# A change to a kernel

A Trainium2 kernel in Tile. Each change is traced through the code before it is run; then its result is given, and at the end why.

## The inputs

From the reference program:

~~~python
D_MODEL = 1024
BATCH = 1
SEQ = 1024
DEPTH = 1
D_CONV_BR = D_MODEL
CONV_A_WIDTH = 3
SSM_EXPAND = 2
D_SSM = SSM_EXPAND * D_MODEL
SSM_HEAD_DIM = 64
SSM_HEADS = D_SSM // SSM_HEAD_DIM
SSM_GROUPS = 4
HEADS_PER_GROUP = SSM_HEADS // SSM_GROUPS
SSM_STATE = 128
SSM_CONV_WIDTH = 4
SSM_CHUNK = 128
D_XBC = D_SSM + 2 * SSM_GROUPS * SSM_STATE
SPLIT_SIZES = (
    D_CONV_BR,
    D_CONV_BR,
    D_CONV_BR,
    D_CONV_BR,
    D_SSM,
    D_XBC,
    SSM_HEADS,
    D_MODEL,
    D_MODEL,
)
N_IN = sum(SPLIT_SIZES)
DEEPNORM_ALPHA = (2 * DEPTH) ** 0.25
DEEPNORM_BETA = (8 * DEPTH) ** -0.25
LN_EPS = 1e-5
RMS_EPS = 1e-5
DT_MIN = 1e-3
DT_MAX = 1e-1
A_INIT_MIN = 1.0
A_INIT_MAX = 16.0
kernel_name = "hybrid_shortconv_ssd_gated_merge_deepnorm"
_drawn_inputs = setup_inputs
def setup_inputs(seed: int = 0) -> dict:
    key = jax.random.key(seed)
    ks = jax.random.split(key, 20)
    f32 = jnp.float32
    nrm = lambda k, shape, s: jax.random.normal(k, shape, f32) * s
    x = jax.random.normal(ks[0], (BATCH, SEQ, D_MODEL), f32)
    ln_in_g = 1.0 + nrm(ks[1], (D_MODEL,), 0.02)
    ln_in_b = nrm(ks[2], (D_MODEL,), 0.02)
    w_in = nrm(ks[3], (DEPTH, D_MODEL, N_IN), D_MODEL ** -0.5)
    conv_a_w = nrm(ks[4], (DEPTH, CONV_A_WIDTH, D_CONV_BR), CONV_A_WIDTH ** -0.5)
    w_a_out = nrm(ks[5], (DEPTH, D_CONV_BR, D_MODEL), DEEPNORM_BETA * D_CONV_BR ** -0.5)
    conv_s_w = nrm(ks[6], (DEPTH, SSM_CONV_WIDTH, D_XBC), SSM_CONV_WIDTH ** -0.5)
    conv_s_b = nrm(ks[7], (DEPTH, D_XBC), 0.01)
    u = jax.random.uniform(ks[8], (DEPTH, SSM_HEADS), f32)
    dt0 = jnp.exp(u * (math.log(DT_MAX) - math.log(DT_MIN)) + math.log(DT_MIN))
    dt_bias = dt0 + jnp.log(-jnp.expm1(-dt0))
    a_log = jnp.log(jax.random.uniform(ks[9], (DEPTH, SSM_HEADS), f32, A_INIT_MIN, A_INIT_MAX))
    d_skip = 1.0 + nrm(ks[10], (DEPTH, SSM_HEADS), 0.1)
    norm_s_g = 1.0 + nrm(ks[11], (DEPTH, D_SSM), 0.02)
    w_s_out = nrm(ks[12], (DEPTH, D_SSM, D_MODEL), DEEPNORM_BETA * D_SSM ** -0.5)
    w_o = nrm(ks[13], (DEPTH, D_MODEL, D_MODEL), DEEPNORM_BETA * D_MODEL ** -0.5)
    ln_g = 1.0 + nrm(ks[14], (DEPTH, D_MODEL), 0.02)
    ln_b = nrm(ks[15], (DEPTH, D_MODEL), 0.02)
    return {"x": x, "ln_in_g": ln_in_g, "ln_in_b": ln_in_b, "w_in": w_in,
            "conv_a_w": conv_a_w, "w_a_out": w_a_out, "conv_s_w": conv_s_w, "conv_s_b": conv_s_b,
            "dt_bias": dt_bias, "a_log": a_log, "d_skip": d_skip, "norm_s_g": norm_s_g,
            "w_s_out": w_s_out, "w_o": w_o, "ln_g": ln_g, "ln_b": ln_b}
def setup_inputs(seed=0):
    import zlib
    import numpy as np
    out = dict(_drawn_inputs(seed))
    spreads = {}
    factors = {'conv_s_b': 8.0, 'd_skip': 4.519, 'norm_s_g': 8.0, 'ln_g': 2.878, 'ln_b': 2.865}
    for name, (base, spread) in spreads.items():
        noise = np.random.default_rng([zlib.crc32(name.encode()), seed]).standard_normal(out[name].shape)
        drawn = base * np.exp(spread * noise) if base else spread * noise
        out[name] = __import__('jax').numpy.asarray(drawn.astype(out[name].dtype))
    for name, factor in factors.items():
        out[name] = (out[name] * factor).astype(out[name].dtype)
    return out
~~~

## The kernel

This version passes the check below. Parts that the changes do not touch are left out, as marked.

~~~python
from contextlib import ExitStack
import concourse.bass as bass
import concourse.tile as tile
from concourse import mybir
from concourse._compat import with_exitstack
F32 = mybir.dt.float32
F32R = mybir.dt.float32r
AF = mybir.ActivationFunctionType
ALU = mybir.AluOpType
PSUM = bass.MemoryType.PSUM
P = 128
L = 1024
D = 1024
KT = D // P
HALF = 512
NCH = 8
H = 32
G = 4
HD = 64
HG = 4
ALPHA = 2.0 ** 0.25
EPS = 1e-5
T_U, T_B, T_C, T_ZA, T_ZS, T_X, T_BM, T_CM, T_GA, T_GS = 0, 8, 16, 24, 32, 48, 64, 68, 72, 80
C_CW, C_CB, C_CA, C_LG, C_LB, C_NG, C_D = 0, 96, 120, 144, 152, 160, 176
@with_exitstack
def trunk_kernel(ctx: ExitStack, tc: tile.TileContext, x, w_in, w_dt, w_a, w_s, w_o, par, con,
                 dt_bias, a_log, ln_in_g, ln_in_b, ln_g, ln_b, out):
    nc = tc.nc
# ... lines 29 to 35 stand in the diff
    ecum_d = tc.dram_tile([H, L], F32, name="ecum_d")
    ssq_d = [tc.dram_tile([1, L], F32, name=f"ssq_d{g}") for g in range(G)]
    rst_d = [tc.dram_tile([1, L], F32, name=f"rst_d{g}") for g in range(G)]
    cst = ctx.enter_context(tc.tile_pool(name="cst", bufs=1))
    con_t = cst.tile([P, 512], F32, name="con_t")
    ident, upper, slow, ones = (con_t[:, i * P:(i + 1) * P] for i in range(4))
    par_t = cst.tile([P, 192], F32, name="par_t")
    def pc(col):
        return par_t[:, col:col + 1]
    eps_t = cst.tile([P, 1], F32, name="eps_t")
    V.memset(eps_t, EPS)
    mv_t = cst.tile([P, NCH, 2], F32, name="mv_t")
    rs_t = cst.tile([P, NCH], F32, name="rs_t")
    nb_t = cst.tile([P, NCH], F32, name="nb_t")
# ... lines 50 to 53 left out
    def rsqrt(pool, r, v, n, tag):
        ve = pool.tile([P, n], F32, tag=tag + "a", name=tag + "a")
        q = pool.tile([P, n], F32, tag=tag + "b", name=tag + "b")
        S.activation(q, v, AF.Sqrt, bias=eps_t, scale=1.0)
        V.tensor_scalar(ve, v, EPS, -0.5, ALU.add, ALU.mult)
        V.reciprocal(r, q)
        if n == 1:
            V.scalar_tensor_tensor(q, r, ve, r, ALU.mult, ALU.mult)
        else:
            V.tensor_tensor(q, r, r, ALU.mult)
            V.tensor_tensor(q, q, ve, ALU.mult)
        V.scalar_tensor_tensor(r, q, 1.5, r, ALU.add, ALU.mult)
    def finish_stats(pool, st, mv, rs, nb, tag):
        V.bn_aggr(mv, st)
        rsqrt(pool, rs, mv[:, 1:2], 1, tag)
        V.scalar_tensor_tensor(nb, mv[:, 0:1], -1.0, rs, ALU.mult, ALU.mult)
    def sub_split(lo, full, hi, eng):
        return eng.tensor_tensor(lo, full, hi.bitcast(F32), ALU.subtract)
# ... lines 72 to 74 left out
    def pin(keep):
        traced, new = nc.cur_bb.bb.instructions, []
        for ins in reversed(traced):
            if ins is seen[0]:
                break
            new.append(ins)
        seen[0] = traced[-1]
        for ins in reversed(new if keep else []):
            if ins.engine in behind:
                tc.add_manual_dep(ins, behind[ins.engine].name,
                                  mybir.DependencyInfo(mybir.DependencyClass.NoSync, mybir.DependencyReason.DATA),
                                  reason="pin")
            behind[ins.engine] = ins
    hp = tc.alloc_tile_pool(name="hp", bufs=1, side="right", reuse_waits="tile")
    ap = ctx.enter_context(tc.tile_pool(name="A", bufs=1, reuse_waits="tile"))
    pa = ctx.enter_context(tc.tile_pool(name="PA", bufs=1, space=PSUM, reuse_waits="tile"))
    est = tc.alloc_tile_pool(name="E", bufs=1, reuse_waits="tile")
    def unit(i, name):
# ... lines 93 to 100 stand in the diff
        return ap.tile([P, HALF], F32, tag="raw", name=name, bufs=8)
    def bank(tag, name):
        return pa.tile([P, HALF], F32, tag=tag, name=name, bufs={"U": 2, "yy": 2}.get(tag, 1))
    B = {}
    PLACE = {"t2": 0, "t1": 1, "t3": 2, "t4": 3}
    def b_unit(n, k):
        i = 4 * k + PLACE[n] if n in PLACE else 16 + 4 * ("b11", "b21", "b22").index(n) + k
        B[n, k] = unit(i, f"{n}_{k}")
# ... lines 109 to 118 stand in the diff
        return ("cv", T_X + 2 * i, T_X + 2 * i + 1)
    def zp(i):
        return ("zs", T_ZS + 2 * i, T_ZS + 2 * i + 1)
    conv_pairs = [(("uc", T_U + i, T_C + i), ("bz", T_B + i, T_ZA + i)) for i in range(KT)]
    gates = [("ga", T_GA + 2 * i, T_GA + 2 * i + 1) for i in range(4)]
    gates += [("gs", T_GS + 2 * i, T_GS + 2 * i + 1) for i in range(4)]
    EARLY = 3
    pairs = [zp(0), zp(1), gates[0], ("cv", T_BM, T_CM), xp(0), xp(1)]
    group_at = {0: len(pairs) - 1}
    for g in range(1, G):
        pairs += [("cv", T_BM + g, T_CM + g), *conv_pairs[2 * g - 2], xp(2 * g), zp(2 * g), *conv_pairs[2 * g - 1],
                  xp(2 * g + 1), zp(2 * g + 1)]
        group_at[g] = len(pairs) - 1
    pairs += [gates[1], *conv_pairs[6], gates[2], gates[3], *conv_pairs[7], gates[4], gates[5], gates[6], gates[7]]
    NP = len(pairs)
    assert NP == 44
    items = [("p", p, j) for p in range(EARLY) for j in (1, 2)]
    items += [("p", p, j) for j in (3, 6, 5, 7, 4) for p in range(EARLY)]
    late = None
    for p in range(EARLY, NP):
        items += [("p", p, 1)] + ([late] if late else []) + [("p", p, j) for j in (2, 6, 5, 7, 4)]
# ... lines 140 to 146 stand in the diff
        if n >= len(items) or items[n][:2] in raws or items[n] in raws:
            return
        kind, i, j = items[n]
        if kind == "p":
            blocks = {}
            for w in ("a11", "a12", "a21", "a22"):
                k0 = (int(w[2]) - 1) * HALF
                r = est.tile([P, HALF], F32, name=f"e{i}_{w}") if i < 2 else rawt(f"raw{i}_{w}")
                SP.dma_start(r, w_in[pairs[i][int(w[1])], :, k0:k0 + HALF])
                blocks[w] = r
            raws[kind, i] = blocks
        else:
            r = rawt(f"raw_{kind}{i}_{j}")
            SP.dma_start(r, w_a[i, :, j * HALF:(j + 1) * HALF] if kind == "a" else
                         w_s[4 * i + j // 2, :, j % 2 * HALF:(j % 2 + 1) * HALF])
            raws[items[n]] = r
    def combine(p):
# ... lines 164 to 166 left out
        s1, s2 = (est.tile([P, HALF], F32, name=f"e{n}_{p}") if p < 2 and n == "s1" else
                  r["a11"] if p < 2 else ap.tile([P, HALF], F32, tag=n, name=f"{n}_{p}") for n in ("s1", "s2"))
        Gp.tensor_tensor(s1, r["a21"], r["a22"], ALU.add)
        if p < 2:
            Gp.tensor_tensor(r["a21"], r["a11"], r["a21"], ALU.subtract)
            Gp.tensor_tensor(s2, s1, r["a11"], ALU.subtract)
        else:
            Gp.tensor_tensor(s2, s1, r["a11"], ALU.subtract)
            Gp.tensor_tensor(r["a21"], r["a11"], r["a21"], ALU.subtract)
        s1s[p] = {"s1": s1, "s3": r["a21"], "s2": s2}
    def combine_last(p):
# ... lines 178 to 180 left out
        Gp.tensor_tensor(a12, a12, s1s[p]["s2"], ALU.subtract)
        s1s[p]["s4"] = a12
    def source(n):
        kind, i, j = items[n]
        if kind != "p":
            return raws[items[n]]
# ... lines 187 to 194 left out
    def prep_hi(n, eng=None):
        if n >= len(items) or n in his:
            return
        fetch(n)
        src = source(n)
        kind, i, j = items[n]
        hi = his[n] = ap.tile([P, 4, P], F32R, tag="whi", name=f"whi{kind}{i}_{j}", bufs=LA + 1)
        if eng is None:
            S.activation(flat(hi), src, AF.Copy)
        else:
            eng.tensor_copy(flat(hi), src)
    def prep_lo(n):
        if n >= len(items) or n in ops:
            return None
        kind, i, j = items[n]
        lo = ap.tile([P, 4, P], F32R, tag="wlo", name=f"wlo{kind}{i}_{j}", bufs=LA)
        ops[n] = his[n], lo
        return sub_split(flat(lo), source(n), flat(his[n]), V)
    def prep(n, eng=None):
        prep_hi(n, eng)
        return prep_lo(n)
    xs = []
    for s in range(NCH):
        xt = full_unit(s, f"x{s}")
        SP.dma_start(xt, x[s * P:(s + 1) * P, :])
        xs.append(xt)
        if s == 3:
            SP.dma_start(con_t, con)
            SP.dma_start(par_t, par)
            wdt_raw = rawt("wdt_raw")[:, :KT * H].rearrange("p (k h) -> p k h", k=KT)
            SP.dma_start(wdt_raw, w_dt)
            fetch(0)
    db_t, al_t = (cdec_t.rearrange("p h c -> p (h c)")[:, i * H:(i + 1) * H] for i in range(2))
    SP.dma_start(db_t, dt_bias.partition_broadcast(P))
    SP.dma_start(al_t, a_log.partition_broadcast(P))
    wdt = est.tile([P, KT, 2 * H], F32R, name="wdt")
    warm = rawt("warm")
    dT = [rawt("dT0"), rawt("dT1")]
# ... lines 233 to 237 left out
    def q(eng, f):
        if eng in last:
            with tc.issue_after(last[eng].ins):
# ... lines 241 to 243 left out
        last[eng] = ins
        return ins
    lst = {}
    def stats(s, i):
        if i == 0:
            lst[s] = cst.tile([P, 2, 6], F32, tag="lst", name=f"lst{s}", bufs=2)
        q(V, lambda: V.bn_stats(lst[s][:, i, :], xs[s][:, i * HALF:(i + 1) * HALF]))
        if i == 1:
            q(V, lambda: V.bn_aggr(mv_t[:, s, :], lst[s]))
    def factors(s, between=lambda: None):
        ss = slice(s, s + 2)
        ve, r0 = (cst.tile([P, 2], F32, tag=f"ln{i}", name=f"ln{i}_{s}") for i in range(2))
        r = rs_t[:, ss]
        q(S, lambda: S.activation(r0, mv_t[:, ss, 1], AF.Sqrt, bias=eps_t, scale=1.0))
        q(V, lambda: V.tensor_scalar(ve, mv_t[:, ss, 1], EPS, -0.5, ALU.add, ALU.mult))
        between()
        q(V, lambda: V.reciprocal(r, r0))
        q(V, lambda: V.tensor_tensor(r0, r, r, ALU.mult))
        q(V, lambda: V.tensor_tensor(r0, r0, ve, ALU.mult))
        q(V, lambda: V.scalar_tensor_tensor(r, r0, 1.5, r, ALU.add, ALU.mult))
        q(V, lambda: V.scalar_tensor_tensor(nb_t[:, ss], mv_t[:, ss, 0], -1.0, r, ALU.mult, ALU.mult))
    def norm(s, eng):
        xt, r, nb = xs[s], rs_t[:, s:s + 1], nb_t[:, s:s + 1]
        if eng is V:
            q(V, lambda: V.tensor_scalar(xt, xt, r, nb, ALU.mult, ALU.add))
        else:
            q(S, lambda: S.activation(xt, xt, AF.Identity, bias=nb, scale=r))
    hf = [{}, {}]
    def evac(hf_i, k, ps):
        if k % 4 not in hf[hf_i]:
            hf[hf_i][k % 4] = full_unit(8 + 2 * (k % 4) + hf_i, f"hf{hf_i}{k % 4}")
        full = hf[hf_i][k % 4][:, k // 4 * HALF:(k // 4 + 1) * HALF]
        q(S, lambda: S.activation(full, ps, AF.Identity, bias=pc(C_LB + k), scale=pc(C_LG + k)))
        name = {(0, 0): "b11", (0, 1): "b21", (1, 1): "b22"}.get((hf_i, k // 4))
        if name:
            u = b_unit(name, k % 4)
            q(V, lambda: V.tensor_copy(u[:, 0, :], full))
            q(V, lambda: sub_split(u[:, 1, :], full, u[:, 0, :], V))
# ... lines 282 to 284 left out
    trs = [bank(t, f"tr0{i}") for i, t in enumerate(("U", "cx", "yy", "yy", "U", "c4", "tr", "st"))]
# ... lines 286 to 294 left out
    Gp.tensor_copy(wdt[:, :, 0:H], wdt_raw)
    Gp.tensor_tensor(wdt[:, :, H:], wdt_raw, wdt[:, :, 0:H].bitcast(F32), ALU.subtract)
    with tc.issue_after(last[V].ins):
        last[V] = prep(0, V)
    for s in (0, 1, 3, 2):
        for k in range(KT):
            PE.transpose(trs[k][:, s % 4 * P:(s % 4 + 1) * P], xs[s][:, k * P:(k + 1) * P], ident)
    for k in range(KT):
        evac(0, k, trs[k])
# ... lines 304 to 316 left out
    def second_half():
        order = (0, 4, 1, 5, 2, 6, 3, 7)
        trs = {k: bank(("c4", "tr", "st")[i % 3], f"tr1{k}") for i, k in enumerate(order)}
        for k in order:
            for s in (4, 5, 7, 6):
                PE.transpose(trs[k][:, s % 4 * P:(s % 4 + 1) * P], xs[s][:, k * P:(k + 1) * P], ident)
            evac(1, k, trs[k])
    def quarter_sums():
        for k in range(4):
            b11, b21 = hf[0][k][:, :HALF], hf[0][k][:, HALF:]
            b12, b22 = hf[1][k][:, :HALF], hf[1][k][:, HALF:]
            tt = cv(f"t12_{k}"), cv(f"t34_{k}")
            t = {"t1": tt[0][:, :HALF], "t2": tt[0][:, HALF:], "t3": tt[1][:, :HALF], "t4": tt[1][:, HALF:]}
# ... lines 330 to 333 left out
            for n in ("t2", "t1", "t3", "t4"):
                u = b_unit(n, k)
                S.activation(u[:, 0, :], t[n], AF.Copy)
                sub_split(u[:, 1, :], t[n], u[:, 0, :], V)
    def dt_project(hf_i):
        dps = bank("c4", f"dps{hf_i}")
        steps = [(k, "b11") for k in range(4)] + ([(k, "t1") for k in range(4)] if hf_i else [])
        steps += [(k, "b22" if hf_i else "b21") for k in range(4, KT)]
        for i, (k, n) in enumerate(steps):
# ... lines 343 to 345 left out
        S.activation(dT[hf_i][:2 * H, :], dps[:2 * H, :], AF.Copy)
    w4 = []
    def dt_turn():
# ... lines 349 to 352 left out
        w4.append(cv("w4").rearrange("p (i h c) -> p i h c", i=4, h=H))
        v = w4[0][:, 0]
        S.activation(v, trd3[:, :, 0:H].rearrange("p c h -> p h c"), AF.Copy)
        V.tensor_tensor(v, v, trd3[:, :, H:].rearrange("p c h -> p h c"), ALU.add)
        V.tensor_tensor(v, v, db_t.unsqueeze(2).to_broadcast([P, H, NCH]), ALU.add)
    def dt_steps():
# ... lines 359 to 362 left out
        S.activation(e, e, AF.Exp, bias=0.0, scale=-1.0)
# ... lines 364 to 397 left out
        for i in range(2):
            rows = slice(i * 16, (i + 1) * 16)
            SP.dma_start(cum_d[rows, :].rearrange("h (c l) -> (h c) l", c=NCH), cT[:, i, :])
            SP.dma_start(ecum_d[rows, :].rearrange("h (c l) -> (h c) l", c=NCH), eT[:, i, :])
        yield
    kept, taken = {}, set()
    def take(p, o1, o2):
        kind, ta, tb = pairs[p]
        if kind == "uc":
            i = ta - T_U
            def scale():
                kept[i] = cv(f"acc{i}")
                S.activation(kept[i], o1, AF.Copy, scale=pc(C_CA + 3 * i + 2))
            def conv():
                acc = kept[i]
                for d in (1, 2):
                    V.scalar_tensor_tensor(acc[:, d:], o1[:, :L - d], pc(C_CA + 3 * i + 2 - d), acc[:, d:], ALU.mult, ALU.add)
            steps = [lambda: V.tensor_tensor(o1, o2, o1, ALU.mult), scale, conv]
        elif kind == "bz":
            i = ta - T_B
            def first():
                V.tensor_tensor(o1, o1, kept.pop(i), ALU.mult)
                S.activation(o2, o2, AF.Silu)
            steps = [first, lambda: V.tensor_tensor(o2, o2, o1, ALU.mult), lambda: SP.dma_start(ya_d[i], o2)]
        elif kind == "cv":
            o = {}
            def bias(t, r):
                j = t - T_X
                o[t] = cv(f"cv{t}")
                S.activation(o[t], r, AF.Identity, bias=pc(C_CB + j), scale=pc(C_CW + 4 * j + 3))
            def tap(t, r, d):
                c = C_CW + 4 * (t - T_X) + 3 - d
                V.scalar_tensor_tensor(o[t][:, d:], r[:, :L - d], pc(c), o[t][:, d:], ALU.mult, ALU.add)
# ... lines 431 to 434 left out
            steps = [lambda: bias(ta, o1), lambda: (tap(ta, o1, 1), bias(tb, o2)), lambda: tap(ta, o1, 2),
                     lambda: tap(ta, o1, 3), lambda: (tap(tb, o2, 1), close(ta)), lambda: tap(tb, o2, 2),
                     lambda: tap(tb, o2, 3), lambda: close(tb)]
        else:
            def gate(t, r):
                S.activation(r, r, AF.Silu if kind == "zs" else AF.Sigmoid)
                S.dma_start({"zs": lambda: zs_d[(t - T_ZS) // 4][:, (t - T_ZS) % 4, :], "ga": lambda: sga_d[t - T_GA],
                             "gs": lambda: sgs_d[t - T_GS]}[kind](), r)
            steps = [lambda: gate(ta, o1), lambda: gate(tb, o2)]
        steps[-1] = (lambda f: lambda: (f(), taken.add(p)))(steps[-1])
# ... lines 445 to 447 left out
        else:
            for d, f in enumerate(steps):
                later.setdefault(now[0] + d, []).append(f)
    later, now = {}, [0]
    sd = {}
    XT, ZS, BC, EM, YT, XD, XW, CB, BS, ST = ({} for _ in range(10))
    def srows(g, c):
        return slice(c * P, (c + 1) * P)
    def s_load(n):
        g, c = divmod(n, NCH)
        cs = srows(g, c)
        for i in range(2):
            EM[n, i] = sd["p"].tile([P, HG, P], F32, tag="em", name=f"em{n}_{i}", bufs=4)
            h0 = 8 * g + 4 * i
            SP.dma_start(EM[n, i], cum_d[h0:h0 + HG, cs].partition_broadcast(P))
        BC[n] = sd["p"].tile([P, 2, P], F32, tag="bc", name=f"bc{n}", bufs=2)
        SP.dma_start(BC[n], bc_d[g][:, :, cs])
    def s_load_x(n):
        g, c = divmod(n, NCH)
        XT[n] = sd["p"].tile([P, 4, P], F32, tag="x", name=f"xT{n}", bufs=2)
        SP.dma_start(XT[n], xg_d[g][:, :, srows(g, c)])
    def s_load_y(n):
        g, c = divmod(n, NCH)
        YT[n] = sd["p"].tile([P, 4, P], F32, tag="y", name=f"y{n}", bufs=2)
        if c > 0:
            for i in range(2):
                src = ecum_d[8 * g:8 * g + 8, srows(g, c)].rearrange("(t i) l -> i t l", i=2)[i]
                SP.dma_start(YT[n][i * HD:(i + 1) * HD], src.partition_broadcast(HD))
    def s_load_z(n):
        g, c = divmod(n, NCH)
        ZS[n] = sd["p"].tile([P, 4, P], F32, tag="z", name=f"z{n}", bufs=1)
        SP.dma_start(ZS[n], zs_d[g][:, :, srows(g, c)])
    def s_decay(n, i):
        g, c = divmod(n, NCH)
        em = EM[n, i]
        for h in range(HG):
            S.activation(em[:, h, :], em[:, h, :], AF.Relu, bias=cum_t[:, 8 * g + 4 * i + h, c:c + 1], scale=-1.0)
        for j in range(2 if i else 0):
            S.activation(EM[n, j], EM[n, j], AF.Exp, bias=0.0, scale=-1.0)
    def s_turn(n, i):
        g, c = divmod(n, NCH)
        ps = bank("tr", f"tr{n}_{i}")
# ... lines 490 to 492 left out
        if i == 0:
# ... lines 494 to 496 left out
            CB[n] = sd["p"].tile([P, P], F32, tag="cb", name=f"cb{n}", bufs=1)
            V.tensor_tensor(CB[n], ps[:, 384:512], upper, ALU.mult)
            if c < NCH - 1:
                BS[n] = sd["p"].tile([P, P], F32, tag="bs", name=f"bs{n}", bufs=2)
                S.activation(BS[n], ps[:, 256:384], AF.Copy)
        xd = sd["p"].tile([P, HG, HD], F32, tag="xd", name=f"xd{n}_{i}", bufs=2)
        V.tensor_tensor(xd, ps[:, 0:256].rearrange("p (h d) -> p h d", h=HG),
                        dt_t[:, hs, c].unsqueeze(2).to_broadcast([P, HG, HD]), ALU.mult)
        XD[n, i] = xd
    def s_mask(n):
        for i in range(2):
            V.tensor_tensor(EM[n, i], EM[n, i], CB[n].unsqueeze(1).to_broadcast([P, HG, P]), ALU.mult)
    def s_weigh(n):
        g, c = divmod(n, NCH)
        for i in range(2 if c < NCH - 1 else 0):
            hs = slice(8 * g + 4 * i, 8 * g + 4 * i + HG)
            xw = XW[n, i] = sd["p"].tile([P, HG, HD], F32, tag="xw", name=f"xw{n}_{i}", bufs=2)
            Gp.tensor_tensor(xw, XD[n, i], dte_t[:, hs, c].unsqueeze(2).to_broadcast([P, HG, HD]), ALU.mult)
    YA, YB, NS_ = {}, {}, {}
    def s_main(n):
        g, c = divmod(n, NCH)
# ... lines 518 to 528 left out
        if c < NCH - 1:
            st = bank("st", f"st{n}")
            for i in range(2):
                PE.matmul(st[:, i * 256:(i + 1) * 256], lhsT=BS[n], rhs=XW[n, i].rearrange("p h d -> p (h d)"),
                          start=True, stop=True)
            if c == 0:
                ST[g] = sd["p"].tile([P, HALF], F32, tag="S", name=f"S{g}", bufs=1)
                S.activation(ST[g], st, AF.Copy)
            else:
                s3 = ST[g].rearrange("p (h d) -> p h d", h=8)
                Gp.tensor_tensor(s3, s3, cdec_t[:, 8 * g:8 * g + 8, c].unsqueeze(2).to_broadcast([P, 8, HD]), ALU.mult)
                NS_[n] = st
    def s_state(n):
        if n in NS_:
            g = n // NCH
            V.tensor_tensor(ST[g], NS_[n], ST[g], ALU.add)
    def s_rows(n):
        g, c = divmod(n, NCH)
        y = YT[n].rearrange("p t l -> p (t l)")
        if c > 0:
            V.tensor_tensor(y, YB[n], y, ALU.mult)
            V.tensor_tensor(y, YA[n], y, ALU.add)
        else:
            S.activation(y, YA[n], AF.Copy)
    def s_gate(n):
        g, c = divmod(n, NCH)
        y = YT[n]
        for t in range(4):
            V.scalar_tensor_tensor(y[:, t, :], XT[n][:, t, :], pc(C_D + 4 * g + t), y[:, t, :], ALU.mult, ALU.add)
    def s_gate_z(n):
        V.tensor_tensor(YT[n], YT[n], ZS[n], ALU.mult)
    def s_square(n):
        S.activation(ZS[n], YT[n], AF.Square)
    def s_fold(n):
        z = ZS[n]
        Gp.tensor_tensor(z[:, 0:2, :], z[:, 0:2, :], z[:, 2:4, :], ALU.add)
        Gp.tensor_tensor(z[:, 0, :], z[:, 0, :], z[:, 1, :], ALU.add)
    def s_store(n):
        g, c = divmod(n, NCH)
        SP.dma_start(gat_d[g][:, :, srows(g, c)], YT[n])
    def s_sum(n):
        g, c = divmod(n, NCH)
        ps = bank("tr", f"trs{n}")
        PE.matmul(ps[0:1, 256:384], lhsT=ones[:, 0:1], rhs=ZS[n][:, 0, :], start=True, stop=True)
        row = sd["p"].tile([1, P], F32, tag="row", name=f"row{n}", bufs=1)
        S.activation(row, ps[0:1, 256:384], AF.Copy, scale=1.0 / 512.0)
# ... lines 575 to 577 left out
    def group_rstd(g):
        ms = cst.tile([P, NCH], F32, tag="ms", name=f"ms{g}")
        Gp.dma_start(ms, ssq_d[g].squeeze(0).rearrange("(p c) -> p c", c=NCH))
        r = cst.tile([P, NCH], F32, tag="rr", name=f"rr{g}")
        rsqrt(cst, r, ms, NCH, "rq")
        Gp.dma_start(rst_d[g].squeeze(0).rearrange("(p c) -> p c", c=NCH), r)
    NS = G * NCH
    micro = []
    def stage(*fs):
        fs = [f for f in fs if f[1] < NS]
        if fs:
            micro.append((max(f[1] for f in fs) // NCH, fs))
# ... lines 590 to 597 left out
        stage((s_main, n), (s_decay, n + 1, 0), (s_load_z, n))
        stage((s_rows, n), (s_decay, n + 1, 1), (s_load, n + 2))
        stage((s_gate, n))
        stage((s_turn, n + 1, 0), (s_gate_z, n), (s_load_y, n + 1))
        stage((s_turn, n + 1, 1), (s_square, n), (s_state, n), (s_load_x, n + 2))
        stage((s_mask, n + 1), (s_weigh, n + 1), (s_fold, n))
        stage((s_sum, n), (s_store, n))
    def start_post():
        sd["p"].release()
        xp_ = sd["x"] = tc.alloc_tile_pool(name="X", bufs=1, reuse_waits="tile")
        for k in range(KT):
# ... lines 609 to 639 stand in the diff
        return bank(("U", "cx", "yy", "tr", "U", "c4", "yy", "st")[n_bank[0] % 8], name)
    def mm3(ps, hi, lo, k, u, start, stop):
        PE.matmul(ps, lhsT=hi[:, k, :], rhs=u[:, 0, :], start=start, stop=False)
        PE.matmul(ps, lhsT=hi[:, k, :], rhs=u[:, 1, :], start=False, stop=False)
# ... lines 644 to 652 stand in the diff
                abank[hf_i] = pbank(f"p_wa{j}_{hf_i}")
            for k in range(4):
                mm3(abank[hf_i], hi, lo, k, Y["a", 4 * kh + k, hf_i], kh == 0 and k == 0, kh == 1 and k == 3)
        if kh == 1:
            banks = dict(abank)
            def gate():
                for hf_i in range(2):
# ... lines 660 to 749 stand in the diff
             (0, 4): "cx", (1, 4): "tr", (2, 4): "st"}
    def item_p(p, j, hi, lo):
        early = p < EARLY
        if j == 1:
            U[p] = bank(EBANK[p, 1] if early else "U", f"pU{p}")
            O[p] = [otile(f"oa{p}") if p != 2 else est.tile([P, L], F32, name="oa2"), None]
        if O[p][1] is None and (j == 7 or early and j == 5):
            O[p][1] = otile(f"ob{p}") if p != 2 else est.tile([P, L], F32, name="ob2")
        if j in (1, 6, 7):
            ps = U[p]
        elif early:
            ps = bank(EBANK[p, j], f"p{j}_{p}")
        elif j in (5, 3):
# ... lines 763 to 765 left out
        else:
            ps = bank("cx", f"p{j}_{p}")
        bn = PROD[j][1]
        for k in range(4):
            first = k == 0 and (early and j in (1, 2, 3, 4, 5) or j in (1, 2, 5, 4))
            u = B[bn, k]
            PE.matmul(ps, lhsT=hi[:, k, :], rhs=u[:, 0, :], start=first, stop=False, skip_group_check=True)
            PE.matmul(ps, lhsT=hi[:, k, :], rhs=u[:, 1, :], start=False, stop=False, skip_group_check=True)
            PE.matmul(ps, lhsT=lo[:, k, :], rhs=u[:, 0, :], start=False, stop=(k == 3), skip_group_check=True)
        oa, ob = O[p]
        oal, oah = oa[:, :HALF], oa[:, HALF:]
        if ob is not None:
            obl, obh = ob[:, :HALF], ob[:, HALF:]
        def add(out, psum, more):
            f = lambda: V.tensor_tensor(out, psum, more, ALU.add)
            if early:
                f()
            else:
                sums.setdefault(now[0] + 1, []).append(f)
        if j == 1:
            S.activation(oal, ps, AF.Copy)
        elif j == 2:
            add(oal, ps, oal)
        elif j == 4:
            add(obl, ps, obl)
            if early:
                take(p, *O.pop(p))
        elif early:
            if j == 3:
                S.activation(oah, ps, AF.Copy)
            elif j == 6:
                add(oah, ps, oah)
            elif j == 5:
                add(oah, ps, oah)
                S.activation(obh, ps, AF.Copy)
            else:
                add(obh, ps, obh)
                S.activation(obl, ps, AF.Copy)
        elif j == 6:
            S.activation(oah, ps, AF.Copy)
        elif j == 7:
            S.activation(obl, ps, AF.Copy)
            add(obh, C4[p], obl)
        elif j == 3:
            add(oah, ps, oah)
            sums[now[0] + 1].append(lambda: take(p, *O.pop(p)))
    sums = {}
    first_of = {}
    for n, it in enumerate(items):
        if it[0] == "p" and it[2] == 1:
            first_of[n] = it[1]
    START = 7 * EARLY
    dt_work, first_cv = None, -1
    for n, (kind, i, j) in enumerate(items):
        now[0] = n
# ... lines 821 to 834 left out
        hi, lo = ops.pop(n)
        ops[n] = None
        if kind == "p":
            item_p(i, j, hi, lo)
            if n == 2 * EARLY - 1:
                dt_project(0)
                second_half()
            if n == 3 * EARLY - 1:
                quarter_sums()
            if n == 4 * EARLY + 1:
                dt_project(1)
                dt_turn()
            if n == START - 1:
                est.release()
# ... lines 849 to 856 stand in the diff
            if next(dt_work, "done") == "done":
                dt_work = None
        for f in sums.pop(n, ()):
            f()
        for f in later.pop(n, ()):
            f()
        if kind == "p" and n >= START:
            if micro:
                if group_at[micro[0][0]] in taken:
                    for f, *a in micro.pop(0)[1]:
# ... lines 867 to 885 stand in the diff
        for k in range(KT):
            mh, ml = (M[k, s // 4][:, v, s % 4 * P:(s % 4 + 1) * P] for v in range(2))
            w = WO[k, lo // HALF]
            cols = slice(lo % HALF, lo % HALF + n)
            PE.matmul(ps, lhsT=mh, rhs=w[:, 0, cols], start=(k == 0), stop=False)
            PE.matmul(ps, lhsT=mh, rhs=w[:, 1, cols], start=False, stop=False)
            PE.matmul(ps, lhsT=ml, rhs=w[:, 0, cols], start=False, stop=(k == KT - 1))
        V.tensor_tensor(res[s][:, sl], ps, res[s][:, sl], ALU.add)
        V.bn_stats(st[s][:, i, :], res[s][:, sl])
    def norm_out(s, n):
        last_row = s == NCH - 1
        r = res[s]
        mv = cst.tile([P, 2], F32, tag="mv", name=f"mv{s}", bufs=2)
        rs, nb = (cst.tile([P, 1], F32, tag="w" + n_, name=f"{n_}{s}", bufs=2) for n_ in ("rs", "nb"))
        finish_stats(cst, st[s][:, :n, :], mv, rs, nb, "lo")
        cut = 832 if last_row else 0
        if last_row:
            V.scalar_tensor_tensor(r[:, :cut], r[:, :cut], mv[:, 0:1], lg[:, :cut], ALU.subtract, ALU.mult)
            V.scalar_tensor_tensor(r[:, :cut], r[:, :cut], rs, lb[:, :cut], ALU.mult, ALU.add)
            S.dma_start(out[s * P:(s + 1) * P, :cut], r[:, :cut])
        sl = slice(cut, D)
        S.activation(r[:, sl], r[:, sl], AF.Identity, bias=nb, scale=rs)
# ... lines 908 to 915 stand in the diff
        if s == 0:
            st[1] = cst.tile([P, 3, 6], F32, tag="st", name="st1", bufs=2)
            for i in range(2):
                for t in range(2):
                    project(t, i, i * HALF, HALF)
        elif s == NCH - 1:
            for i, (lo, n) in enumerate(((0, 512), (512, 256), (768, 256))):
                project(s, i, lo, n)
        elif s > 1:
            for i in range(2):
# ... lines 926 to 931 stand in the diff
def _layout(inputs):
    import numpy as np
    a = {k: np.asarray(v) for k, v in inputs.items()}
    w = a["w_in"][0]
    main = np.concatenate([w[:, :9216], w[:, 9248:]], axis=1)
    def tiles(m):
        k, n = m.shape
        return m.reshape(k // P, P, n // P, P).transpose(2, 1, 0, 3).reshape(n // P, P, k)
    def cols(m):
        return m.reshape(-1, P).T
    csw, caw = a["conv_s_w"][0], a["conv_a_w"][0]
    par = np.concatenate([
        csw.reshape(4, 24, P).transpose(2, 1, 0).reshape(P, 96),
        cols(a["conv_s_b"][0]),
        caw.reshape(3, KT, P).transpose(2, 1, 0).reshape(P, 24),
        cols(a["ln_in_g"]), cols(a["ln_in_b"]), cols(a["norm_s_g"][0]),
# ... lines 948 to 952 left out
    return {
        "x": a["x"][0],
        "w_in": tiles(main),
        "w_dt": w[:, 9216:9248].reshape(KT, P, H).transpose(1, 0, 2),
        "w_a": tiles(a["w_a_out"][0]),
        "w_s": a["w_s_out"][0].reshape(G, 4, P, 4, 2, P).transpose(0, 3, 2, 4, 1, 5).reshape(16, P, D),
        "w_o": a["w_o"][0].reshape(KT, P, D),
        "par": par, "con": con,
        "dt_bias": a["dt_bias"][0], "a_log": a["a_log"][0],
        "ln_in_g": a["ln_in_g"], "ln_in_b": a["ln_in_b"],
        "ln_g": a["ln_g"][0], "ln_b": a["ln_b"][0],
    }
def kernel(**inputs):
# ... lines 966 to 972 left out
    for name, a in _layout(inputs).items():
        a = _np.ascontiguousarray(a)
        arrays[f"in_{name}_dram"] = a
        args.append(nc.dram_tensor(f"in_{name}_dram", a.shape, _mybir.dt.from_np(a.dtype), kind="ExternalInput").ap())
    args.append(nc.dram_tensor("out_0_dram", (L, D), F32, kind="ExternalOutput").ap())
# ... lines 978 to 980 left out
    return r.results[0]["out_0_dram"].reshape(1, L, D)
~~~

## The check

Each version is built for the chip and then run in the instruction-level simulator with its race detector on. The run must end, and the outputs must be finite and agree with the reference within bounds. A version can fail by a data race, a semaphore race, a deadlock, NaN or inf, wrong values, a read of memory that it has not written, or a refusal by the build. The simulator fills memory that was never written with NaN and refuses most reads of bytes that still belong to an earlier tile. Tile gives a tile its slot at its first write; tiles of one tag take their slots in the order in which the code first writes them, while other ready work may be reordered; a deadlock over slots is found when the kernel is built.

## Change 1, to the kernel above

~~~diff
--- before.py
+++ after.py
@@ -29,7 +29,7 @@
     V, S, Gp, PE, SP = nc.vector, nc.scalar, nc.gpsimd, nc.tensor, nc.sync
     def dram(name, n):
         return [tc.dram_tile([P, L], F32, name=f"{name}{j}") for j in range(n)]
-    yag_d, sgs_d, sga_d, ya_d, res_d = (dram(n, KT) for n in ("yag_d", "sgs_d", "sga_d", "ya_d", "res_d"))
+    yag_d, sgs_d, sga_d, ya_d = (dram(n, KT) for n in ("yag_d", "sgs_d", "sga_d", "ya_d"))
     xg_d, gat_d, zs_d = ([tc.dram_tile([P, 4, L], F32, name=f"{n}{g}") for g in range(G)] for n in ("xg_d", "gat_d", "zs_d"))
     bc_d = [tc.dram_tile([P, 2, L], F32, name=f"bc_d{g}") for g in range(G)]
     cum_d = tc.dram_tile([H, L], F32, name="cum_d")
@@ -93,8 +93,12 @@
         return hp.tile([P, 2, HALF], F32R, tag=f"q{i}", name=name)
     def full_unit(i, name):
         return hp.tile([P, L], F32, tag=f"q{i}", name=name)
-    def otile(name):
-        return ap.tile([P, L], F32, tag="O", name=name, bufs=4)
+    n_o = [0]
+    def otile(name, i=None):
+        if i is None:
+            i = n_o[0] % 4
+            n_o[0] += 1
+        return ap.tile([P, L], F32, tag=f"O{i}", name=name)
     def cv(name):
         return ap.tile([P, L], F32, tag="cv", name=name, bufs=2)
     def rawt(name):
@@ -109,10 +113,6 @@
         return B[n, k]
     POST = [16 + k for k in range(4)] + [20 + k for k in range(4)]
     POST += [4 * k + PLACE[n] for n in ("t2", "t1", "t3", "t4") for k in range(4)] + [24 + k for k in range(4)]
-    n_post = [0]
-    def post_unit(name):
-        n_post[0] += 1
-        return unit(POST[(n_post[0] - 1) % 28], name)
     PROD = {1: ("a11", "b11"), 2: ("a12", "b21"), 3: ("s4", "b22"), 4: ("a22", "t4"),
             5: ("s1", "t1"), 6: ("s2", "t2"), 7: ("s3", "t3")}
     def xp(i):
@@ -140,7 +140,11 @@
         late = ("p", p, 3)
     items.append(late)
     items += [("a", j, kh) for j in range(KT) for kh in range(2)]
-    items += [("s", g, j) for g in range(G) for j in range(KT)]
+    WAVE = 3
+    s_order = [(g, j) for gs in ((0, 1), (2, 3)) for j in range(WAVE) for g in gs]
+    s_order += [(g, j) for j in range(WAVE, KT) for g in range(G)]
+    items += [("s", g, j) for g, j in s_order]
+    item_at = {it: n for n, it in enumerate(items)}
     LA, LF = 3, 5
     raws, s1s, ops = {}, {}, {}
     def fetch(n):
@@ -609,31 +613,44 @@
             r = xtile(k % 7, f"ya{k}")
             SP.dma_start(r, ya_d[k])
             ya_raw[k] = r
+    def turn_ya(k):
+        halves("a", k, ya_raw[k], (2 * k, 2 * k + 1), eng=Gp)
     def xtile(i, name, dt=F32, shape=(P, L)):
         return sd["x"].tile(list(shape), dt, tag=f"x{i}", name=name)
-    ya_raw, Y, acc, sga, M, WO = {}, {}, {}, {}, {}, {}
-    def halves(s, k, src, rest_later=False):
+    ya_raw, Y, sga, M, WO, sy = {}, {}, {}, {}, {}, {}
+    def post_unit(i, name):
+        return unit(POST[i], name) if i < 28 else xtile(i - 28, name, F32R, (P, 2, HALF))
+    def halves(s, k, src, places, rest_later=False, eng=None):
         parts = [src[:, hf_i * HALF:(hf_i + 1) * HALF] for hf_i in range(2)]
-        us = [post_unit(f"{s}_{k}{hf_i}") for hf_i in range(2)]
+        us = [post_unit(i, f"{s}_{k}{hf_i}") for hf_i, i in enumerate(places)]
         for hf_i in range(2):
             Y[s, k, hf_i] = us[hf_i]
             S.activation(us[hf_i][:, 0, :], parts[hf_i], AF.Copy)
         def rests():
-            for u, part in zip(us, parts):
-                sub_split(u[:, 1, :], part, u[:, 0, :], V)
+            for u, part, e in zip(us, parts, (V, eng or V)):
+                sub_split(u[:, 1, :], part, u[:, 0, :], e)
         if rest_later:
             later.setdefault(now[0] + 1, []).append(rests)
         else:
             rests()
-    def prep_y(g, k):
-        rb = otile(f"rb{g}_{k}")
-        SP.dma_start(rb, rst_d[g].squeeze(0).partition_broadcast(P))
-        y = otile(f"gt{4 * g + k}")
+    YP = list(range(16, 32)) + list(range(16))
+    GT = [("x", 4), ("x", 5), ("x", 6), ("o", 2), ("o", 3)]
+    rb_t = {}
+    def place(where, name):
+        kind, i = where
+        return xtile(i, name) if kind == "x" else otile(name, i) if kind == "o" else cv(name)
+    def prep_y(t):
+        g, k = divmod(t, 4)
+        if k == 0:
+            rb_t[g] = cv(f"rb{g}")
+            SP.dma_start(rb_t[g], rst_d[g].squeeze(0).partition_broadcast(P))
+        rb = rb_t[g]
+        y = place(GT[t % 5], f"gt{t}")
         SP.dma_start(y, gat_d[g][:, k, :])
         def work():
-            V.scalar_tensor_tensor(y, y, pc(C_NG + 4 * g + k), rb, ALU.mult, ALU.mult)
-            halves(f"y{g}", k, y, True)
-        later.setdefault(now[0] + (2 if items[now[0]][0] == "s" else 1), []).append(work)
+            V.scalar_tensor_tensor(y, y, pc(C_NG + t), rb, ALU.mult, ALU.mult)
+            halves("y", t, y, YP[2 * t:2 * t + 2], True)
+        later.setdefault(now[0] + 1, []).append(work)
     n_bank = [0]
     def pbank(name):
         n_bank[0] += 1
@@ -644,9 +661,16 @@
         PE.matmul(ps, lhsT=lo[:, k, :], rhs=u[:, 0, :], start=False, stop=stop)
     hcols = (slice(0, HALF), slice(HALF, L))
     abank = {}
+    a0, s0 = item_at["a", 0, 0], item_at["s", 0, 0]
+    y_at = {n: t for t, n in enumerate([a0 + i for i in (1, 3, 5, 6, 8, 10, 11, 13, 14, 15)] + [s0 + i for i in range(5)])}
+    y_at[s0 + 5] = 15
+    SG = [("x", 5), ("x", 6), ("x", 4), ("c", 0), ("c", 0), ("o", 2), ("o", 3), ("o", 1)]
+    gy_at = {s0 + 5: 0, s0 + 7: 1, s0 + 9: 2}
+    for j in range(WAVE, KT):
+        gy_at[item_at["s", 1 if j == KT - 1 else 0, j]] = j
     def item_a(j, kh, hi, lo):
         if kh == 0:
-            sga[j] = otile(f"sga{j}")
+            sga[j] = otile(f"sga{j}", j % 2)
             SP.dma_start(sga[j], sga_d[j])
         for hf_i in range(2):
             if kh == 0:
@@ -660,90 +684,83 @@
                     V.tensor_tensor(sga[j][:, hcols[hf_i]], banks[hf_i], sga[j][:, hcols[hf_i]], ALU.mult)
             sums.setdefault(now[0] + 1, []).append(gate)
             later.setdefault(now[0] + 2, []).append(lambda: SP.dma_start(yag_d[j], sga[j]))
-        elif 1 <= j < 7:
-            prep_y((j - 1) // 4, (j - 1) % 4)
     gy = {}
-    def load_gy(j, names=("sg", "yg")):
-        for n in names:
-            gy[n, j] = otile(f"{n}{j}")
-            SP.dma_start(gy[n, j], {"sg": sgs_d, "yg": yag_d}[n][j])
-    def split_wo(k, hf_i, u):
-        r = rawt(f"raw_wo{k}_{hf_i}")
-        SP.dma_start(r, w_o[k, :, hcols[hf_i]])
+    def load_gy(j):
+        M[j] = place(SG[j], f"sg{j}")
+        SP.dma_start(M[j], sgs_d[j])
+        gy[j] = otile(f"yg{j}", j % 2 if j < KT - 1 else 0)
+        SP.dma_start(gy[j], yag_d[j])
+    def split_m(j, hf_i, u):
+        part = M[j][:, hcols[hf_i]]
+        M[j, hf_i] = u
+        S.activation(u[:, 0, :], part, AF.Copy)
+        sub_split(u[:, 1, :], part, u[:, 0, :], V)
+    raw_wo = {}
+    def load_wo(k, hf_i):
+        raw_wo[k, hf_i] = rawt(f"raw_wo{k}_{hf_i}")
+        SP.dma_start(raw_wo[k, hf_i], w_o[k, :, hcols[hf_i]])
+    def split_wo(k, hf_i, u, eng=None):
         WO[k, hf_i] = u
-        def work():
-            S.activation(u[:, 0, :], r, AF.Copy)
-            sub_split(u[:, 1, :], r, u[:, 0, :], V)
-        if hf_i:
-            work()
-        else:
-            later.setdefault(now[0] + 1, []).append(work)
-    norm_t = {}
+        r = raw_wo.pop((k, hf_i))
+        S.activation(u[:, 0, :], r, AF.Copy)
+        sub_split(u[:, 1, :], r, u[:, 0, :], eng or V)
+    norm_t, res = {}, {}
+    def load_norm(n, where, src):
+        t = norm_t[n] = post_unit_f(*where, n)
+        SP.dma_start(t, src.partition_broadcast(P))
+    def post_unit_f(kind, i, name):
+        return full_unit(POST[i], name) if kind == "q" else place((kind, i), name)
+    RES = [("q", 2), ("q", 3), ("o", 0), ("o", 3), ("o", 1)]
+    def load_res(s):
+        r = res[s] = post_unit_f(*RES[s % 5], f"res{s}")
+        SP.dma_start(r, x[s * P:(s + 1) * P, :])
     def residual(s):
-        if s == 0:
-            for i, (n, src) in enumerate((("ag", ln_in_g), ("ab", ln_in_b))):
-                t = norm_t[n] = full_unit(POST[20 + i], n)
-                SP.dma_start(t, src.partition_broadcast(P))
-        r = full_unit(POST[22 + s % 2], f"rs{s}")
-        SP.dma_start(r, x[s * P:(s + 1) * P, :])
-        def work():
-            if s == 0:
-                for t in norm_t.values():
-                    S.activation(t, t, AF.Copy, scale=ALPHA)
-            S.activation(r, r, AF.Identity, bias=nb_t[:, s:s + 1], scale=rs_t[:, s:s + 1])
-            Gp.tensor_tensor(r, r, norm_t["ag"], ALU.mult)
-            Gp.tensor_tensor(r, r, norm_t["ab"], ALU.add)
-            Gp.dma_start(res_d[s], r)
-        later.setdefault(now[0] + 1, []).append(work)
+        r = res[s]
+        S.activation(r, r, AF.Identity, bias=nb_t[:, s:s + 1], scale=rs_t[:, s:s + 1])
+        Gp.tensor_tensor(r, r, norm_t["ag"], ALU.mult)
+        Gp.tensor_tensor(r, r, norm_t["ab"], ALU.add)
     def item_s(g, j, hi, lo):
         if g == 0:
-            acc[j] = xtile(j, f"acc{j}") if j < 7 else cv("acc7")
-        ps = [pbank(f"p_ws{g}_{j}_{i}") for i in range(2)]
+            sy[j] = [pbank(f"p_ws{j}_{i}") for i in range(2)]
+        ps = sy[j]
         for hf_i in range(2):
             for k in range(4):
-                mm3(ps[hf_i], hi, lo, k, Y[f"y{g}", k, hf_i], k == 0, k == 3)
-        if g < 3 and j in (1, 3, 5, 7)[:4 if g < 2 else 2]:
-            y_next = 4 * g + 6 + j // 2
-            prep_y(y_next // 4, y_next % 4)
-        if g in (1, 2) and j % 2 == 0:
-            residual(4 * (g - 1) + j // 2)
-        if g == 1 and j == KT - 1:
-            load_gy(0)
-        if g == 2 and j < KT - 1:
-            load_gy(j + 1)
-        if g == 2 and j == KT - 1 or g == 3 and j < KT - 1:
-            load_gy((j + 1) % KT, ("sg",))
+                mm3(ps[hf_i], hi, lo, k, Y["y", 4 * g + k, hf_i], g == 0 and k == 0, g == G - 1 and k == 3)
         def evac():
             for hf_i in range(2):
                 sl = hcols[hf_i]
-                part = acc[j][:, sl]
-                if g == 0:
-                    S.activation(part, ps[hf_i], AF.Copy)
-                elif g < 3:
-                    V.tensor_tensor(part, ps[hf_i], part, ALU.add)
-                    if g == 2:
-                        V.tensor_tensor(part, part, gy["sg", j][:, sl], ALU.mult)
-                        V.tensor_tensor(part, part, gy["yg", j][:, sl], ALU.add)
-                else:
-                    sg = gy["sg", j][:, sl]
-                    V.tensor_tensor(sg, ps[hf_i], sg, ALU.mult)
-                    V.tensor_tensor(part, part, sg, ALU.add)
-                    u = M[j, hf_i] = post_unit(f"m{j}_{hf_i}")
-                    S.activation(u[:, 0, :], part, AF.Copy)
-                    sub_split(u[:, 1, :], part, u[:, 0, :], V)
-        if g == 3 and j == KT - 1:
-            evac()
-        else:
-            sums.setdefault(now[0] + 1, []).append(evac)
-        if g == 3:
-            if j < 4:
-                split_wo(j, 0, unit(POST[8 + j], f"wo{j}_0"))
-            if 1 <= j < 5:
-                split_wo(3 + j, 0, xtile(j - 1, f"wo{3 + j}_0", F32R, (P, 2, HALF)))
-            if j == 5:
-                for n, i, src in (("lg", 4, ln_g), ("lb", 5, ln_b)):
-                    norm_t[n] = xtile(i, n)
-                    SP.dma_start(norm_t[n], src.partition_broadcast(P))
+                V.tensor_tensor(M[j][:, sl], ps[hf_i], M[j][:, sl], ALU.mult)
+                V.tensor_tensor(M[j][:, sl], M[j][:, sl], gy[j][:, sl], ALU.add)
+                if j == KT - 1:
+                    split_m(j, hf_i, post_unit(31 if hf_i == 0 else 15, f"m{j}_{hf_i}"))
+        if g == G - 1:
+            if j == KT - 1:
+                evac()
+            else:
+                sums.setdefault(now[0] + 1, []).append(evac)
+        if j == KT - 1:
+            if g < 2:
+                for k in range(4 * g, 4 * g + 4):
+                    load_wo(k, 0)
+            else:
+                for k in range(4 * (g - 2), 4 * (g - 2) + 4):
+                    load_wo(k, 1)
+            if g == 1:
+                for k in range(4):
+                    split_m(k, 0, post_unit(16 + k, f"m{k}_0"))
+                    split_wo(k, 0, post_unit(20 + k, f"wo{k}_0"))
+            if g == 2:
+                for k in range(4):
+                    if k < 3:
+                        split_m(4 + k, 0, post_unit(24 + k, f"m{4 + k}_0"))
+                    split_wo(4 + k, 0, post_unit(27 + k, f"wo{4 + k}_0"))
+            if g == 3:
+                for n, i, src in (("ag", 0, ln_in_g), ("ab", 1, ln_in_b)):
+                    load_norm(n, ("q", i), src)
+                for t in range(2):
+                    load_res(t)
+                for k in range(4):
+                    split_wo(k, 1, post_unit(4 + k, f"wo{k}_1"))
     U, C4, O = {}, {}, {}
     EBANK = {(0, 1): "U", (1, 1): "yy", (2, 1): "yy", (0, 2): "cx", (1, 2): "U", (2, 2): "cx",
              (0, 3): "c4", (1, 3): "tr", (2, 3): "st", (0, 5): "cx", (1, 5): "tr", (2, 5): "st",
@@ -849,8 +866,15 @@
                 sd["p"] = tc.alloc_tile_pool(name="S", bufs=1, reuse_waits="tile")
         elif kind == "a":
             item_a(i, j, hi, lo)
+            if i == 0 and j == 0:
+                turn_ya(6)
+                turn_ya(7)
         else:
             item_s(i, j, hi, lo)
+        if n in y_at:
+            prep_y(y_at[n])
+        if n in gy_at:
+            load_gy(gy_at[n])
         if n == START - 1:
             dt_work = dt_steps()
         if n >= START and dt_work is not None and n != first_cv:
@@ -867,19 +891,25 @@
                         f(*a)
                 if not micro:
                     start_post()
-            if i == NP - 1 and j in (2, 6, 5, 7):
+            if i == NP - 1 and j in (2, 6, 5, 7, 4, 3):
                 assert not micro
-                for k in range(2):
-                    kk = 2 * (2, 6, 5, 7).index(j) + k
-                    halves("a", kk, ya_raw[kk])
+                turn_ya((2, 6, 5, 7, 4, 3).index(j))
         pin(n >= START)
-    for k in range(KT):
-        split_wo(k, 1, unit(POST[12 + k], f"wo{k}_1"))
+    for n in norm_t.values():
+        S.activation(n, n, AF.Copy, scale=ALPHA)
+    residual(0)
+    for k in range(4, KT):
+        split_wo(k, 1, post_unit(4 + k, f"wo{k}_1"))
+    residual(1)
+    load_res(2)
+    for k, i in enumerate((12, 13, 14, 33, 34, 32)):
+        split_m(k, 1, post_unit(i, f"m{k}_1"))
+    split_m(6, 1, ap.tile([P, 2, HALF], F32R, tag="cv", name="m6_1", bufs=2))
+    load_norm("lg", ("c", 0), ln_g)
+    load_norm("lb", ("o", 2), ln_b)
+    residual(2)
     lg, lb = norm_t["lg"], norm_t["lb"]
-    res, st = {}, {}
-    def load_res(s):
-        res[s] = otile(f"res{s}")
-        SP.dma_start(res[s], res_d[s])
+    st = {}
     def project(s, i, lo, n):
         sl = slice(lo, lo + n)
         ps = pbank(f"p_wo{s}_{i}")[:, :n]
@@ -908,8 +938,6 @@
         Gp.tensor_tensor(r[:, sl], r[:, sl], lg[:, sl], ALU.mult)
         Gp.tensor_tensor(r[:, sl], r[:, sl], lb[:, sl], ALU.add)
         SP.dma_start(out[s * P:(s + 1) * P, sl], r[:, sl])
-    for s in range(3):
-        load_res(s)
     for s in range(NCH):
         if s != 1:
             st[s] = cst.tile([P, 3, 6], F32, tag="st", name=f"st{s}", bufs=2)
@@ -926,6 +954,7 @@
                 project(s, i, i * HALF, HALF)
         if s + 3 < NCH:
             load_res(s + 3)
+            residual(s + 3)
         norm_out(s, 3 if s == NCH - 1 else 2)
     sd["x"].release()
     hp.release()
~~~

### Trace

1. The hunks, in order.
- `res_d` is removed; the residual stays in SBUF.
- `otile`: tag `O` with four buffers becomes tags `O0`..`O3`, one buffer each, round-robin or chosen by index.
- The counting `post_unit` is removed.
- The `s` items are reordered by `WAVE = 3`; `item_at` is added.
- `turn_ya`, an indexed `post_unit` (28 and up maps to `x{i-28}`), `halves` with places and a GpSimd option, and `prep_y(t)` with `rb` in `cv` and `y` in `GT`.
- The tables `y_at`, `SG` and `gy_at`; `sga` sits in `O{j%2}`.
- `load_gy`, `split_m`, `load_wo`, `split_wo`, `load_res`, `residual`; `item_s` accumulates four groups in PSUM.
- The main loop calls `turn_ya(6)`, `turn_ya(7)`, `prep_y` and `load_gy`.
- The last pair turns `ya` 0..5.
- The tail splits `wo` and `m`, loads `lg` and `lb`, and runs `residual(s + 3)`.

2. Pair phase. The round-robin makes a four-slot rotation: allocation n waits for n-4. `O1` now waits for exactly that tile, and its readers come earlier in the stream. The size stays 4 x 4 KiB. Pool `X` keeps `x0`..`x6`; the highest index used is 34-28 = 6.

3. `turn_ya`. `ya0..5` go into POST 0..11 at j = 2, 6, 5, 7, 4, 3 of the last pair.
- POST 0-3 hold `b11` (read by j=1) and 4-7 hold `b21` (j=2), so they are free for turns 0 to 3.
- Turn 4 (j=4) takes POST 8, 9 (`t2`, j=6). Turn 5 takes 10, 11.
- Turns 6 and 7 take `t1` (j=5), also done.
- `ya7` shares `x0` with `ya0`, which turn 0 frees.
- Item (a,0,0) reads only `Y["a",0..3]`, and (a,0,1) follows turns 6 and 7.
- The GpSimd `sub_split` has SBUF operands only. Its float32r output has the same form as the printed `Gp.tensor_tensor(wdt[:, :, H:], ...)`, so the operand types are legal there.

4. Timing of `Y["y"]`. With s0 = a0+16, `prep_y(t)` runs at a0+1, 3, 5, 6, 8, 10, 11, 13, 14, 15 for t = 0..9, at s0..s0+4 for t = 10..14, and at s0+5 for t = 15. `work` follows one item later and `rests` two items later.
- s0 is (0,0) and needs t 0..3. s0+1 is (1,0) and needs t7, whose rests are at a0+15.
- s0+6 is (2,0) and needs t11, whose rests are at s0+3.
- s0+7 is (3,0) and needs t15: work at s0+6, rests at `later[s0+7]`.

`later.pop(n)` runs after `item_s` of the same n. So `rests` of t15 is traced after the matmuls of item s0+7.

5. Does (3,0) read the low half before it is written? At s0+5, after the item, `prep_y(15)` appends `work` to `later[now[0] + 1]`, which is `later[s0+6]`. At n = s0+6 the order is `item_s(2,0)`, then `later.pop(s0+6)`, which runs `work`. That calls `halves("y", 15, y, YP[30:32], True)`, writes `us[hf][:, 0, :]`, and appends `rests` to `later[s0+7]`.

The order is checked: the first `s_order` part for gs (0,1) gives (0,0), (1,0), (0,1), (1,1), (0,2), (1,2) at s0..s0+5. Then (2,0) is s0+6 and (3,0) is s0+7.

At n = s0+7, `item_s(3, 0, ...)` runs `mm3(..., Y["y", 12 + k, hf_i], ...)`. For k = 3 its second matmul has `rhs=u[:, 1, :]` of `Y["y",15,hf]`. The only writer of those bytes under that tile is `sub_split(u[:, 1, :], part, ...)` in `rests`, which the printed loop reaches only at `for f in later.pop(n, ())`, below the item.

6. Could another pop come earlier? Lines 821 to 834, between `now[0] = n` and `ops.pop(n)`, are left out. The printed code shows one `later.pop(n, ())`, after the item, and the verdict rests on it.

The passing code offers a cross-check. Its last tile, y_next = 4*2+6+1 = 15, was prepared at (2,3) with delay 2, so its rests fell at (2,6), before (3,0). The margin existed there. The separate line `y_at[s0 + 5] = 15` leaves the rests one item late. A slot at s0+4 would have met the deadline, but t14 holds it.

7. What those bytes hold. `YP[30:32]` is [14, 15], so POST 14, 15, the units that held `a_7` halves from `turn_ya(7)`. The new tile `y_150` gets the slot at its first write, the high half at s0+6, after (a,7,1) has released it. Bytes `[:, 1, :]` are still those of `a_70`. In trace order the matmul read precedes the `rests` write, so Tile orders the write after the read. The read therefore meets another tile's bytes on every schedule, which the simulator refuses.

8. Slots that could stop the build first.
- t8 takes POST 0, 1 (work a0+15), held by `a_0`, last read at a0+14. t9 takes 2, 3 likewise.
- t12 takes POST 8, 9 at s0+3, last read at a0+15.
- t6 and t7 take POST 28..31 = `x0..x3`, freed by turns 1, 2, 3 and 7.
- t3 takes `O2` at a0+6 and t4 `O3`, long after the last pair's `take`.
- `rb2` at a0+14 reuses the `cv` slot of `rb0`, last read at a0+7. `rb3` at s0+2 follows `rb1`, last read at a0+14.

No cycle appears in these.

9. PSUM. `pbank` cycles U, cx, yy, tr, U, c4, yy, st over eight slots. The wave holds six consecutive banks, then j=3 takes the other two at s0+12. j=4 at s0+16 reuses those of j=0, evacuated at s0+8. Each bank has `start` only at g = 0, k = 0, and one group per bank.

10. `gy` and `M`.
- `sg0` goes to `x5` at s0+5 (gt11, rests s0+3). `yg0` goes to `O0` after the `yag_d` stores.
- `sg2` goes to `x4` at s0+9 (gt15, rests s0+7).
- `sg3` and `sg4` take the `cv` slots of `rb2` and `rb3`, both finished.
- `yg2` at s0+9 follows `yg0`, read at s0+8.
- `yg7` goes to `O0` at (1,7), after evac 6 at (0,7).

11. Tail.
- At (1,7) POST 16..23 (t0..t3, last read by (0,7)) are reused. At (2,7) POST 24..30 follow (1,7).
- `m7_1` takes POST 15 after its own matmuls, `m7_0` takes `x3`.
- `m3_1` in `x5` follows `sg0`, whose last split is k=0 of that loop. `m6_1` and `lg` follow `sg3` and `sg4`, split just before.
- `norm_t` holds only `ag` and `ab` when scaled by ALPHA.
- `res5` follows `res0`, finished by `norm_out(0)`.
- The `raw` tag sees four loads per item, with each split one item later, within eight buffers.

12. Weighing. The slot and bank checks close, so the build should go through. The certain fault is step 5: item (3,0) reads the low halves of `Y["y",15,*]` before `rests` writes them, and those bytes belong to the earlier `a_7` tiles. The forecast is a refused read of another tile's data. The residual doubt is the unprinted head of the loop.

Verdict before the run: it reads memory that it has not written, or goes out of bounds (chance of passing: 12 in 100).

### Result

The version read memory that it had not written, or went out of bounds.

~~~text
RuntimeError: Attempt to read data for sbuf tensor y_150_10513 (id: 1676) accessed memory that's potentially conflicting with
  - a_70_9636 (line 93, id: 1549)
~~~

## Trying a fix

Step 5 found it: `y_150` is `Y["y",15,0]`, and `a_70` is the earlier tile in its slot `POST[14]`. Item (3,0) at s0+7 needs both parts, so t15 must write its rests with its `work` at s0+6.

~~~diff
--- before.py
+++ after.py
@@ -650,5 +650,5 @@
         def work():
             V.scalar_tensor_tensor(y, y, pc(C_NG + t), rb, ALU.mult, ALU.mult)
-            halves("y", t, y, YP[2 * t:2 * t + 2], True)
+            halves("y", t, y, YP[2 * t:2 * t + 2], t < 15)
         later.setdefault(now[0] + 1, []).append(work)
     n_bank = [0]
~~~

For t15 both parts are now written in `later[s0+6]`, before item s0+7; t0 to t14 keep their order and meet their deadlines. No tile or slot is added, and `a_70` and `a_71` were last read at s0-1. A second fault behind the first remains possible in `M`, the residual or the tail, whose reads had not all been reached, but their recounted slots and PSUM banks close. Chance of passing: 85 in 100.

The patched version passed the check.

The run confirms that the patched version builds and meets the bounds; it was not run on a chip. The patch cures the fault: `t < 15` makes `rests` of tile 15 part of its `work` at s0+6, above item s0+7. It defers no other tile differently, and gives up the one-item gap between the high and low parts for that tile. By recount, tiles 0 to 14 already met their items.

## Why change 1 failed

The rule comes from the code: the main loop traces the item first and `later.pop(n, ())` after it, so a write queued for item n follows that item's matmuls. A deferred low half must therefore be queued for an item before the first one that reads it.

Before the change, tile 15 was prepared at (2,3) and its rests fell at (2,6), ahead of (3,0).

A chip would be harmed too: it would multiply the stale low halves of `a_7` into `sy[0]`, the sum for j = 0. The error is likely small; no run measured it.

The trace in hindsight. Steps 4 and 5 decided it, and step 7 named the earlier owner of the bytes. Step 6 rested on the left-out head of the main loop holding no earlier pop; the message bears that out. Step 3 closed the GpSimd `sub_split` on the likeness to the `wdt` line; the build accepted it, and the patched version keeps it. The slot checks of steps 8 to 11 agree with the build going through and the patched version passing.

To carry over. When preparation with deferred steps, or an item that reads it, is rescheduled, add every delay to the item that starts the preparation and compare the last deferred write with the first item that reads it. Note whether the deferred queue is popped before or after the item.
